# A change to a kernel

A Trainium2 kernel in raw Bass. Each change is traced through the code before it is run; then its result is given, and at the end why.

## The inputs

From the reference program:

~~~python
D_MODEL = 1024
BATCH = 1
SEQ = 256
DEPTH = 1
CTX_LEN = 256
GRID_W = 64
N_MIXERS = 2
EPS = 1e-6
N_MOD = 6
HG_EXPAND = 128
HG_HEADS = D_MODEL // HG_EXPAND
HG_DV = D_MODEL // HG_HEADS
HG_CHUNK = 64
N_HG_PROJ = 5
POOL_WINDOWS = (2, 4, 8, 16)
POOL_GROUPS = len(POOL_WINDOWS)
POOL_GDIM = D_MODEL // POOL_GROUPS
N_EXPERTS = 16
N_EXPERT_GROUPS = 4
EXPERTS_PER_GROUP = N_EXPERTS // N_EXPERT_GROUPS
TOP_K = 2
D_EXPERT = 256
DEPTH_2 = 4
CHUNK = 64
N_MIXERS_2 = 3
N_RET = (DEPTH_2 + 2) // 3
N_CONV = (DEPTH_2 + 1) // 3
N_SB = DEPTH_2 // 3
RET_HEADS = 4
RET_DK = D_MODEL // RET_HEADS
RET_DV = 2 * D_MODEL // RET_HEADS
ROPE_BASE = 10000.0
CONV_WIDTH = 31
SB_HEADS = 16
SB_DH = D_MODEL // SB_HEADS
SB_BLOCK = 128
D_FF = 4 * D_MODEL
_drawn_inputs = setup_inputs
def setup_inputs(seed=0):
    out = dict(first_inputs(seed))
    for name, value in second_inputs(seed + 1).items():
        if name != "x":
            out[name + "_2"] = value
    return out
def setup_inputs(seed=0):
    import zlib
    import numpy as np
    out = dict(_drawn_inputs(seed))
    spreads = {}
    factors = {'ctx': 3.501,
     'c_ctx': 4.236,
     'hg_lb_fwd': 2.786,
     'hg_lb_bwd': 2.729,
     'ret_q_norm_2': 3.88,
     'ret_k_norm_2': 3.925,
     'ret_gn_w_2': 4.004,
     'ret_gn_b_2': 7.964,
     'conv_pw1_b_2': 8.0,
     'conv_dw_b_2': 5.817,
     'conv_ln_w_2': 5.491,
     'conv_ln_b_2': 8.0,
     'conv_pw2_b_2': 7.091,
     'sb_q_norm_2': 8.0,
     'sb_k_norm_2': 26.847,
     'final_norm_2': 8.208}
    for name, (base, spread) in spreads.items():
        noise = np.random.default_rng([zlib.crc32(name.encode()), seed]).standard_normal(out[name].shape)
        drawn = base * np.exp(spread * noise) if base else spread * noise
        out[name] = __import__('jax').numpy.asarray(drawn.astype(out[name].dtype))
    for name, factor in factors.items():
        out[name] = (out[name] * factor).astype(out[name].dtype)
    return out
~~~

## The kernel

This version passes the check below. Parts that the changes do not touch are left out, as marked.

~~~python
from contextlib import ExitStack
import concourse.bass as bass
from concourse import mybir
F32 = mybir.dt.float32
F32R = mybir.dt.float32r
I32 = mybir.dt.int32
ALU = mybir.AluOpType
ACT = mybir.ActivationFunctionType
AX = mybir.AxisListType.X
# ... lines 10 to 16 stand in the diff
C_END = 1792
C_RET, C_COS, C_SIN, C_SB, C_LT = 1792, 3328, 3584, 3840, 4224
# ... lines 19 to 31 left out
class Signal:
# ... lines 33 to 41 left out
    def at(self, *event):
        return self.sem, self.table[event] if self.counted else 1
    def last(self):
        return self.sem, self.n
class Landed:
# ... lines 47 to 51 left out
    def all(self, n):
        return self.sem, 16 * n
class Banks:
# ... lines 55 to 57 left out
    def hold(self, pe, bank, *use):
        for name, value in self.freed.get(self.now.get(bank), ()):
            pe.wait_ge(self.signals[name].sem, value)
        self.now[bank] = use
        self.place[use] = bank
        return bank
    def next(self, pe, group, *use):
        k = self.turn.get(group, 0)
        self.turn[group] = k + 1
        return self.hold(pe, group[k % len(group)], *use)
    def of(self, *use):
        return self.place.get(use, 0)
# ... lines 70 to 75 stand in the diff
        items.append((w[128 * k0:128 * (k0 + nk), n0:n0 + nn].rearrange("(k p) n -> p k n", p=128), nk, nn))
    def cols(w, n0, count):
        for j in range(count):
            plan(w, 0, 8, n0 + 256 * j, 256)
    def rows(w, nk, n0=0):
# ... lines 81 to 87 stand in the diff
        cols(wi, 2048 + 1024 * (u % 2) + 256 * (u // 2), 1)
    def mark(name):
        base[name] = len(items)
# ... lines 91 to 93 left out
    for c in range(2):
        plan(wi, 0, 4, 1024 + 512 * c, 512)
# ... lines 96 to 108 stand in the diff
            plan(I["moe_w_gate"][0, e], 0, 8, 0, 256)
            plan(I["moe_w_up"][0, e], 0, 8, 0, 256)
# ... lines 111 to 140 left out
    rows(I["sb_w_in_2"][0], 8, 2048)
    rows(I["sb_w_out_2"][0], 8)
# ... lines 143 to 149 stand in the diff
        sb = lambda n, s, d=F32: ctx.enter_context(nc.sbuf_tensor(n, s, d))
        values = table.setdefault("values", {})
# ... lines 152 to 155 left out
        prj, trn, mm = signal("pe_project"), signal("pe_transpose"), signal("pe_product")
        whi_, ahi, aps, act = signal("act_weight_hi"), signal("act_hi"), signal("act_evacuate"), signal("act_other")
        wlv, vlo, vps, xr, vec = (signal("dve_weight_lo"), signal("dve_lo"), signal("dve_evacuate"),
# ... lines 159 to 161 left out
        first, rows, xin, consts = (Landed(sem(n)) for n in ("first_landed", "rows_landed", "x_landed", "consts_landed"))
# ... lines 163 to 166 left out
        banks = Banks(signals, table.setdefault("place", {}), table.setdefault("freed", {}))
        bank = [ctx.enter_context(nc.psum_tensor(f"bank{i}", [128, 512], F32)) for i in range(8)]
        X = [sb(f"X{i}", [128, D])[:, :] for i in range(2)]
        raw = [sb(f"raw{i}", [128, 2048]) for i in range(NR)]
        whi = [sb(f"whi{i}", [128, 2048], F32R) for i in range(NS)]
        wlo = [sb(f"wlo{i}", [128, 2048], F32R) for i in range(NS)]
        HH, HL = sb("HH", [128, 4096], F32R), sb("HL", [128, 4096], F32R)
        YH, YL = sb("YH", [128, 2048], F32R), sb("YL", [128, 2048], F32R)
        CST = sb("CST", [128, C_END])
        PRM = sb("PRM", [128, 540])
        SM = sb("SM", [128, 256])
        CS = sb("CS", [128, 32], F32R)
        ARENA = sb("ARENA", [128, 14848])
        RBC = sb("RBC", [128, 256])
        MR = sb("MR", [4, 512])
        G1B, G2B = sb("G1B", [128, D]), sb("G2B", [128, D])
        ar = lambda o, n: ARENA[:, o:o + n]
        ident, ones, blk = CST[:, 0:128], CST[:, 128:256], CST[:, 256:384]
        f32 = lambda ap: ap.bitcast(F32)
# ... lines 186 to 192 stand in the diff
            r = 0
            for what, n in group:
# ... lines 195 to 198 left out
        prm = lambda name, i, n=1: PRM[:, col[name] + i:col[name] + i + n]
        XC = [ar(12000 + 1024 * i, 1024) for i in range(2)]
        H8 = [eight(h[:, 0:2048]) for h in (HH, HL)]
        H16 = [eight(h[:, :]) for h in (HH, HL)]
        HX, HC = [h[:, :, 0:256] for h in H16], [h[:, :, 256:512] for h in H16]
        Y8 = [eight(h[:, :]) for h in (YH, YL)]
        eps = SM[:, 0:1]
# ... lines 206 to 212 stand in the diff
        MODT = SM[:, 80:144].rearrange("p (v t) -> p v t", t=16)
        TM = SM[:, 208:224]
        slot = {0: 0, 1: 1, 3: 2, 4: 3}
        MRS = [MR[:, :], ar(6000, 512)[0:4, :]]
        MS = SM[:, 224:256]
        sh1 = MODT[:, 0, :].rearrange("p (t v) -> p v t", v=2)
        sh2 = MODT[:, 2, :].rearrange("p (t v) -> p v t", v=2)[:, 0, :]
        rbc2 = twice(RBC[:, :])
        LB, LB1 = SM[:, 18:34], SM[:, 34:50]
        QO = eight(ar(0, 2048))
# ... lines 223 to 225 left out
        QE, KE = two(ar(10240, 512)), two(ar(10752, 512))
        QI_ = [two(ar(11264, 512)), two(ar(14336, 512))]
# ... lines 228 to 236 stand in the diff
        rw = RW.rearrange("p (k e) -> p k e", k=8)
        sg, cmb = z(0, 32), z(1, 32)
# ... lines 239 to 243 left out
        RQK = [ar(2048 * s, 2048).rearrange("p (h m n) -> p h m n", h=4, m=2) for s in range(2)]
# ... lines 245 to 262 left out
        BQK = [eight(ar(2048 * s, 2048)) for s in range(2)]
# ... lines 264 to 278 left out
        def sync_program(sp):
            def load(i):
                if i >= len(items):
# ... lines 282 to 288 stand in the diff
                for what, n in PARAMS[k]:
                    ap = I[what]
                    if what == "conv_dw_w_2":
                        src = ap.rearrange("o w (t p) -> (o w t) p", p=128)[124 * (k - 3):124 * (k - 2), :]
                        sp.dma_start(dst[r:r + n, :], src).then_inc(*landed())
                    elif what in ("sb_q_norm_2", "sb_k_norm_2"):
                        sp.dma_start(dst[r:r + 1, 0:64], ap).then_inc(*landed())
                        sp.dma_start(dst[r:r + 1, 64:128], ap).then_inc(*landed())
                    elif len(ap.shape) == 1:
                        sp.dma_start(dst[r:r + n, :], ap.rearrange("(t p) -> t p", p=128)).then_inc(*landed())
# ... lines 299 to 342 left out
            sp.dma_start(FN, I["final_norm_2"].rearrange("(o n) -> o n", o=1).to_broadcast([128, 1024])).then_inc(*finl())
            for i in range(2):
                sp.wait_ge(*vec.at("final", i))
                sp.dma_start(out[0, 128 * i:128 * i + 128, :], XN[i]).then_inc(s_out, 16)
            sp.wait_ge(s_out, 32)
        def tensor_program(pe):
            state = {"next": 0}
            def take():
# ... lines 351 to 361 stand in the diff
                return pe.matmul(ps, ll, rh, start=False, stop=stop)
            def proj_b(use, acts=None, n=256, ready=None):
                a = acts or H8
                bs = [banks.next(pe, RING, "b", use, m) for m in range(n // 256)]
                i, w = take()
                for k in range(8):
                    if ready is not None and k % 2 == 0:
                        pe.wait_ge(*(vlo, plo)[k // 2 % 2].at("n", ready, k // 2))
                    for m in range(2):
                        ps = bank[bs[m]][:, 0:512] if n == 512 else bank[bs[0]][:, 256 * m:256 * m + 256]
                        c = slice(128 * m, 128 * m + 128)
                        begin = k == 0 and (m == 0 or n == 512)
                        ah, al = a[0][:, k, 0:n], a[1][:, k, 0:n]
                        pe.matmul(ps, w[0][:, k, c], ah, start=begin, stop=False, skip_group_check=True)
                        pe.matmul(ps, w[0][:, k, c], al, start=False, stop=False, skip_group_check=True)
                        x = pe.matmul(ps, w[1][:, k, c], ah, start=False, stop=k == 7, skip_group_check=True)
                x.then_inc(*prj("item", i))
                prj.also("b", use)
# ... lines 380 to 402 left out
            def rms_rows(stage):
                banks.hold(pe, 0, "rms", stage)
                pe.wait_ge(*vec.at("rstd", stage))
                for i in range(2):
                    x = pe.matmul(bank[0][:, 128 * i:128 * i + 128], ST[:, 8 + i:9 + i].to_broadcast([128, 128]), ident,
                                  start=True, stop=True)
                x.then_inc(*mm("rms", stage))
            def norm(stage, xs, before=None, late=False):
                for q in range(4):
                    if before is not None:
                        pe.wait_ge(*xr.at("x", before, q // 2))
                        pe.wait_ge(*xr.at("x", before, 2 + q // 2))
                    b = banks.next(pe, RING, "norm", stage, q)
                    for m in range(2):
                        for i in range(2):
                            k = 2 * q + m
                            x = pe.transpose(bank[b][:, 256 * m + 128 * i:256 * m + 128 * i + 128],
                                             xs[i][:, 128 * k:128 * k + 128], ident)
# ... lines 421 to 444 stand in the diff
                        x = pe.transpose(bank[b][:, 4 * k:4 * k + 4], mr[:, 128 * k:128 * k + 128], ident[0:4, 0:4])
                else:
                    x = pe.matmul(bank[b][:, :], CST[0:4, C_SEL:C_SEL + 128], mr, start=True, stop=True)
                x.then_inc(*trn("mod_cols", c))
# ... lines 449 to 455 stand in the diff
                        q = 2 * h + j
                        x = pe.matmul(bank[b][:, 128 * q:128 * q + 128], KE[:, h, s], QE[:, h, s], start=True, stop=True)
# ... lines 458 to 464 stand in the diff
                    x.then_inc(*trn("kdt", u, h))
            def unit_state(u):
                p, d = u // 2, u % 2
# ... lines 468 to 481 stand in the diff
                            if c % 2 != odd:
# ... lines 483 to 487 left out
                x.then_inc(*mm("state", u))
            def unit_out(u):
# ... lines 490 to 495 left out
                for h in range(2):
# ... lines 497 to 502 left out
                    for n, c in enumerate(order):
                        x = pe.matmul(bank[0][:, 256 * h + 64 * c:256 * h + 64 * c + 64], SA[:, h, n, :],
# ... lines 505 to 525 stand in the diff
                    for half in range(2):
# ... lines 527 to 535 left out
                        x.then_inc(*prj("item", i))
                    prj.also("v", c)
# ... lines 538 to 563 stand in the diff
            def moe():
                norm("moe", X, "hg")
# ... lines 566 to 568 left out
                pe.wait_ge(*router.all(3))
# ... lines 570 to 772 left out
            ffn(3)
# ... lines 774 to 792 stand in the diff
            def sum_squares(xs, stage, at=0):
                for q in range(4):
                    square_half(xs[q // 2][:, 512 * (q % 2):512 * (q % 2) + 512], at + q, stage)
# ... lines 796 to 807 stand in the diff
                    m, h = q // 2, q % 2
                    square_half(X[m][:, 512 * h:512 * h + 512], q, stage)
            def unit_gate(u):
                p, d = u // 2, u % 2
                ac.wait_ge(*prj.at("b", ("z", u)))
                if u:
                    ac.wait_ge(*trn.at("kdt", u - 1, 1))
# ... lines 815 to 823 left out
                for h in range(2):
                    q = 8 * d + 2 * p + h
                    ac.activation(tmp[:, h, :], tmp[:, h, :], ACT.Ln, scale=LB1[:, q:q + 1],
                                  bias=LB[:, q:q + 1]).then_inc(*act("logf", u, h))
            def unit_vec(u):
                d = u % 2
                last = 63 if d == 0 else 0
# ... lines 831 to 836 left out
                ac.activation(KE, tmp[:, :, 0:256], ACT.Exp, scale=-1.0).then_inc(*act("ke", u))
# ... lines 838 to 840 left out
                ac.activation(tmp[:, :, 256:512], tmp[:, :, 256:512], ACT.Exp, scale=-1.0).then_inc(*act("kd", u))
            def hgrn():
                ac.wait_ge(*vps.at("columns", 0))
# ... lines 844 to 868 stand in the diff
                for j in range(4):
                    take()
                    ac.wait_ge(*prj.at("b", ("q", j)))
                    b = banks.of("b", ("q", j), 0)
# ... lines 873 to 879 stand in the diff
                    for m in (1, 3):
                        ac.copy(VT[:, m, 512 * c:512 * c + 512], bank[m][:, :]).then_inc(*aps("v", c, m))
                        banks.free(("v", c, m), aps)
# ... lines 883 to 926 stand in the diff
                take()
# ... lines 928 to 931 left out
                for q in range(8):
                    ac.wait_ge(*mm.at("combine", q))
                    b = q % 4
                    ac.copy(CB[:, 2 * q:2 * q + 2, :], bank[b][:, :]).then_inc(*aps("combine", q))
# ... lines 936 to 1099 left out
            def stick():
# ... lines 1101 to 1123 left out
                for q in (1, 3):
                    m, h = q // 2, q % 2
                    ac.wait_ge(*prj.at("acc", ("sb", "v"), q))
                    ac.activation(VS[:, m, 512 * h:512 * h + 512], bank[q][:, :], ACT.Identity,
                                  scale=ST[:, 8 + m:9 + m]).then_inc(*aps("v", "sb", q))
# ... lines 1129 to 1173 left out
            ffn(3)
            rstd("final")
# ... lines 1176 to 1191 stand in the diff
            def columns(k):
                _, n, off = pt[k]
                b = banks.of("columns", k)
                ve.wait_ge(*trn.at("columns", k))
                ve.tensor_copy(PRM[:, off:off + n], bank[b][:, 0:n]).then_inc(*vps("columns", k))
                banks.free(("columns", k), vps)
            def rstd(stage, before, at=0):
                ve.wait_ge(*act.at("x2", before, at + 3))
                p = ST[:, at:at + 4].rearrange("p (i h) -> p i h", h=2)
                ve.tensor_tensor(ST[:, 10:12], p[:, :, 0], p[:, :, 1], ADD).then_inc(*vec("mean2", stage))
                ve.wait_ge(*act.at("rms", stage))
                ve.reciprocal(ST[:, 8:10], ST[:, 12:14]).then_inc(*vec("rstd", stage))
            def rms_rows(stage, before, at=0):
                rstd(stage, before, at)
                ve.wait_ge(*mm.at("rms", stage))
                ve.tensor_copy(RBC[:, :], bank[0][:, 0:256]).then_inc(*vps("rms", stage))
                banks.free(("rms", stage), vps)
                ve.wait_ge(*vps.last())
            def norm(stage, scale, shift, dst, before, at=0, late=False, ft_free=None):
# ... lines 1211 to 1214 left out
                def low_part(q):
                    kk = slice(2 * q, 2 * q + 2)
                    ve.wait_ge(*ahi.at("n", stage, q))
                    ve.tensor_tensor(dst[1][:, kk, :], FT[:, kk, :], f32(dst[0][:, kk, :]), SUB).then_inc(
                        *vlo("n", stage, q))
# ... lines 1220 to 1230 left out
                            x.then_inc(*vps("ft", stage, q))
# ... lines 1232 to 1264 left out
                    ve.tensor_copy(TM, bank[b][:, 0:16]).then_inc(*vps("mod_cols", c))
# ... lines 1266 to 1276 left out
                    ve.tensor_tensor(g, g, bank[b][:, :], ADD).then_inc(*vps("mod_cols", c))
# ... lines 1278 to 1316 left out
            def unit_scores(u):
                d = u % 2
                b = banks.of("scores", u)
                ve.wait_ge(*mm.at("scores", u))
                m = CST[:, (C_MF, C_MB)[d]:(C_MF, C_MB)[d] + 128].bitcast(I32)
                mb = m.rearrange("p (q n) -> p q n", q=1).to_broadcast([128, 4, 128])
                ve.copy_predicated(SC[d].rearrange("p (q n) -> p q n", q=4), mb,
                                   bank[b][:, :].rearrange("p (q n) -> p q n", q=4)).then_inc(*vps("scores", u))
                banks.free(("scores", u), vps)
                b = banks.of("kdt", u, 1)
                ve.wait_ge(*trn.at("kdt", u, 1))
                ve.tensor_copy(KDT[:, 1, :, :], bank[b][:, :]).then_inc(*vps("kdt", u))
                banks.free(("kdt", u, 1), vps)
            def unit_state(u):
                d = u % 2
                order = [0, 1, 2] if d == 0 else [3, 2, 1]
                bs = [banks.of("state", u, n) for n in range(3)]
# ... lines 1334 to 1338 left out
                for n, c in enumerate(order):
                    for h in range(2):
                        b, o = (bs[2], 256 * h + 128 * (n // 2)) if c % 2 else (bs[h], 128 * (n + 1))
                        ve.wait_ge(vec.sem, vec.n - 1)
                        ve.scalar_tensor_tensor(SA[:, h, n + 1, :], SA[:, h, n, :],
                                                DEC[:, 8 * d + 4 * h + c:8 * d + 4 * h + c + 1], bank[b][:, o:o + 128],
                                                MUL, ADD).then_inc(*vec("state", u))
                for n in range(3):
                    banks.free(("state", u, n), vec)
            def hgrn():
# ... lines 1349 to 1367 stand in the diff
                    own(ve.tensor_tensor(mx, a0, a1, ALU.max))
                    ve.tensor_tensor(e0, a0, mx, SUB).then_inc(*vec())
                    ve.tensor_tensor(e1, a1, mx, SUB).then_inc(*vec("lb_max", d))
                    ve.wait_ge(*act.at("lb", d))
                    own(ve.tensor_tensor(mx, e0, e1, ADD))
# ... lines 1373 to 1380 stand in the diff
                for c in range(2):
                    take(2)
                    ve.wait_ge(*prj.at("v", c))
                    for m in (0, 2):
                        ve.tensor_copy(VT[:, m, 512 * c:512 * c + 512], bank[m][:, :]).then_inc(*vps("v", c, m))
                        banks.free(("v", c, m), vps)
# ... lines 1387 to 1424 stand in the diff
                vi = v.rearrange("p g (i j) -> p g i j", j=1).to_broadcast([128, g, n, n])
                vj = v.rearrange("p g (i j) -> p g i j", i=1).to_broadcast([128, g, n, n])
# ... lines 1427 to 1564 left out
                    ve.tensor_tensor(PP, bank[b][:, 0:384], RM[:, h, :], MUL).then_inc(*vps("scores", st, h))
# ... lines 1566 to 1587 left out
                        ve.tensor_tensor(YT[:, s, :], YT[:, s, :], SGT[:, s, :], MUL).then_inc(*vec("gated", st, h, jj))
# ... lines 1589 to 1732 left out
            ve.wait_ge(*vec.last())
            ve.wait_ge(*finl.all(1))
# ... lines 1735 to 1748 stand in the diff
        tensor_program(nc.tensor)
# ... lines 1750 to 1796 left out
    for _ in range(2):
# ... lines 1798 to 1807 left out
~~~

## The check

Each version is built for the chip and then run in the instruction-level simulator with its race detector on. The run must end, and the outputs must be finite and agree with the reference within bounds. A version can fail by a data race, a semaphore race, a deadlock, NaN or inf, wrong values, a read of memory that it has not written, or a refusal by the build. The simulator fills memory that was never written with NaN and refuses most reads of bytes that still belong to an earlier tile. The race detector takes semaphore waits and drains, with what follows from them, as order. Queue order serves between TensorE's matmuls and transposes, except in the row-tile case below; on another engine it does not order a compute instruction's write after an earlier compute instruction's read, whatever the distance. It also counts as data races, when nothing orders them, two engines on one PSUM bank and 32-partition quadrant, reads included; two matmuls from different row tiles of one tiling mode into one bank and quadrant; and two Pool instructions in which different Q7 cores both read or both write the same 16 partitions, the cores being counted from each operand's start partition. A wait on an engine's compute instruction covers its earlier compute instructions. Most reads of SBUF or PSUM bytes last written under another tensor's name are refused, padding included.

## Change 1, to the kernel above

~~~diff
--- before.py
+++ after.py
@@ -10,7 +10,6 @@
 MUL, ADD, SUB = ALU.mult, ALU.add, ALU.subtract
 D = 1024
 EPS = 1e-6
-NRAW = 8
 NEG = -1e30
 NR, NS = 3, 4
 C_ID, C_ONE, C_BLK, C_SEL, C_MF, C_MB, C_RF, C_RB = 0, 128, 256, 384, 512, 640, 768, 1280
@@ -70,6 +69,9 @@
     def free(self, use, *signals):
         self.freed[use] = [(s.name, s.n) for s in signals]
 RING, SIDE = (4, 5, 6, 7), (1, 2, 3)
+UNIT_TILES = [[("mod", 5)], [("mod", 6)], [("mod", 7)], [("gate", 0)], [("mod", 8)], [("gate", 1)],
+              [("mod", 9), ("gate", 2)], [("mod", 10), ("gate", 3), ("mod", 11)]]
+READ_OUT = {3: 0, 5: 1, 7: 2}
 def weights(I):
     items, base = [], {}
     def plan(w, k0, nk, n0, nn):
@@ -81,7 +83,9 @@
         for j in range(nk // 2):
             plan(w, 2 * j, 2, n0, 1024)
     wm, wi = I["w_mod"][0], I["hg_w_in"][0]
+    whole = set()
     def mod(c):
+        whole.update((len(items), len(items) + 1))
         plan(wm, 0, 4, 512 * c, 512)
         plan(wm, 4, 4, 512 * c, 512)
     def gate(u):
@@ -96,13 +100,15 @@
         plan(wi, 4, 4, 1024 + 512 * c, 512)
     gate(0)
     gate(1)
+    mod(4)
     for u in range(8):
-        mod(4 + u)
         if u < 6:
             gate(u + 2)
-        else:
-            cols(wi, 4096 + 256 * (u - 6), u - 5)
-    cols(wi, 4864, 1)
+        for what, n in UNIT_TILES[u]:
+            if what == "mod":
+                mod(n)
+            else:
+                cols(wi, 4096 + 256 * n, 1)
     rows(I["hg_w_out"][0], 8)
     for e in range(17):
         if e < 16:
@@ -143,7 +149,7 @@
     ffn(2)
     ret(1)
     ffn(3)
-    return items, base
+    return items, base, whole
 def build(nc, I, out, table):
     with ExitStack() as ctx:
         sem = lambda n: ctx.enter_context(nc.semaphore(n))
@@ -186,7 +192,9 @@
         two = lambda ap: ap.rearrange("p (m n) -> p m n", m=2)
         eight = lambda ap: ap.rearrange("p (k n) -> p k n", k=8)
         twice = lambda ap: ap.rearrange("p (m n) -> p m n", m=1).to_broadcast([128, 2, 256])
-        items, base = weights(I)
+        items, base, whole = weights(I)
+        split_items = [i for i in range(len(items)) if i not in whole]
+        turn_of = {i: n for n, i in enumerate(split_items)}
         wlow = lambda i: wlv.at("w", i)
         col, pt, at = {}, [], 0
         for k, group in enumerate(PARAMS):
@@ -206,7 +214,7 @@
         RW, RB, LT = ar(12544, 128), ar(12672, 16), SM[:, 176:192]
         XN = [ar(1024 * i, 1024) for i in range(2)]
         TMPA = [XN[1][:, 512 * i:512 * i + 512] for i in range(2)]
-        FT = eight(ar(2048, 2048))
+        FT, FTC = eight(ar(2048, 2048)), eight(ar(8192, 2048))
         ST = SM[:, 160:176]
         cs = SM[:, 2:18].rearrange("p (v k) -> p k v", v=2)
         CSv = CS[:, :].rearrange("p (k v) -> p k v", v=4)
@@ -228,9 +236,9 @@
         SA = ar(11776, 1024).rearrange("p (h i n) -> p h i n", h=2, i=4)
         SC = [ar(12800 + 512 * i, 512) for i in range(2)]
         kd2 = two(ar(13824, 512))
-        SG = eight(ar(10240, 2048))
         DEC = SM[:, 144:160]
-        SQ, RS = eight(ar(6144, 2048)), eight(ar(8192, 2048))
+        HSQ, HSG = ar(9216, 512), ar(9728, 512)
+        HRS = SM[:, 50:54]
         FG = ar(11520, 1024)
         CB = ar(4352, 4096).rearrange("p (e n) -> p e n", e=16)
         z = lambda k, n=16: ar(8448 + 64 * k, n)
@@ -282,7 +290,7 @@
                     return
                 src, nk, nn = items[i]
                 if i >= NR:
-                    sp.wait_ge(*(prj.at("item", i - NR) if i - NR < NRAW else wlow(i - NR)))
+                    sp.wait_ge(*(prj.at("item", i - NR) if i - NR in whole else wlow(i - NR)))
                 sp.dma_start(raw[i % NR][:, :].rearrange("p (k n) -> p k n", k=nk), src).then_inc(s_ld[i % NR], 16)
             def load_rows(k, landed):
                 r, dst = 0, pt[k][0]
@@ -351,11 +359,11 @@
                 i = state["next"]
                 state["next"] += 1
                 nk = items[i][1]
-                if i < NRAW:
+                if i in whole:
                     pe.wait_ge(s_ld[i % NR], 16 * (i // NR + 1))
                     return i, [raw[i % NR][:, :].rearrange("p (k n) -> p k n", k=nk)]
                 pe.wait_ge(*wlow(i))
-                return i, [w[i % NS][:, :].rearrange("p (k n) -> p k n", k=nk) for w in (whi, wlo)]
+                return i, [w[turn_of[i] % NS][:, :].rearrange("p (k n) -> p k n", k=nk) for w in (whi, wlo)]
             def mm3(ps, lh, ll, rh, rl, start, stop):
                 pe.matmul(ps, lh, rh, start=start, stop=False)
                 pe.matmul(ps, lh, rl, start=False, stop=False)
@@ -421,24 +429,21 @@
                     x.then_inc(*trn("norm", stage, q))
                 if not late:
                     rms_rows(stage)
-            def mod_rows(c, group):
-                b = banks.next(pe, group, "mod_rows", c)
+            def mod_rows(c):
+                b = banks.next(pe, SIDE, "mod_rows", c) if c < 4 else banks.hold(pe, 3, "mod_rows", c)
                 if c == 0:
                     pe.wait_ge(*vec.at("cs"))
                 for half in range(2):
-                    i, w = take()
+                    i, (w,) = take()
                     for k in range(4):
-                        for r in range(len(w)):
-                            lhs = CSv[:, 4 * half + k, :]
-                            x = pe.matmul(bank[b][0:4, :], lhs if len(w) == 2 else f32(lhs), w[r][:, k, :],
-                                          start=half == 0 and k == 0 and r == 0,
-                                          stop=half == 1 and k == 3 and r == len(w) - 1)
+                        x = pe.matmul(bank[b][0:4, :], f32(CSv[:, 4 * half + k, :]), w[:, k, :], start=half == 0 and k == 0,
+                                      stop=half == 1 and k == 3)
                     x.then_inc(*prj("item", i))
                 prj.also("mod_rows", c)
-            def mod_cols(c, group):
+            def mod_cols(c):
                 which = c // 2
                 mr = MRS[c % 2] if c < 4 else MR[:, :]
-                b = banks.next(pe, group, "mod_cols", c)
+                b = banks.next(pe, SIDE, "mod_cols", c) if c < 4 else banks.hold(pe, 1, "mod_cols", c)
                 pe.wait_ge(*(act if c < 4 else vec).at("mod_rows", c))
                 if which in slot:
                     for k in range(4):
@@ -449,7 +454,7 @@
             def unit_scores(u):
                 d = u % 2
                 pe.wait_ge(*vec.at("qe", u))
-                b = banks.next(pe, SIDE, "scores", u)
+                b = banks.hold(pe, 1, "scores", u)
                 for h in range(2):
                     for j in range(2):
                         s = slice(128 * j, 128 * j + 128)
@@ -458,7 +463,7 @@
                 x.then_inc(*mm("scores", u))
                 pe.wait_ge(*vec.at("kd", u))
                 for h in range(2):
-                    b = banks.next(pe, SIDE, "kdt", u, h)
+                    b = banks.hold(pe, 2 + h, "kdt", u, h)
                     for i in range(4):
                         src = (kd2[:, h, 0:128], kd2[:, h, 128:256], tmp[:, h, 256:384], tmp[:, h, 384:512])[i]
                         x = pe.transpose(bank[b][:, 128 * i:128 * i + 128], src, ident)
@@ -468,14 +473,14 @@
                 order = [0, 1, 2] if d == 0 else [3, 2, 1]
                 pe.wait_ge(*aps.at("kdt", u))
                 pe.wait_ge(*vps.at("kdt", u))
-                bs = [banks.next(pe, SIDE, "state", u, h) for h in range(2)]
+                bs = [banks.hold(pe, 1 + h, "state", u, h) for h in range(2)]
                 for h in range(2):
                     hc = slice(128 * (2 * p + h), 128 * (2 * p + h) + 128)
                     for i in range(2):
                         pe.matmul(bank[bs[h]][:, 0:128], KDT[:, h, 2 + i, :], VT[:, 2 + i, hc], start=i == 0, stop=i == 1)
                 for odd in range(2):
                     if odd:
-                        bs.append(banks.next(pe, SIDE, "state", u, 2))
+                        bs.append(banks.hold(pe, 3, "state", u, 2))
                     for h in range(2):
                         hc = slice(128 * (2 * p + h), 128 * (2 * p + h) + 128)
                         for n, c in enumerate(order):
@@ -505,21 +510,41 @@
                                       QI_[d][:, h, 64 * c:64 * c + 64], start=False,
                                       stop=d == 1 and h == 1 and n == 3, skip_group_check=True)
                 x.then_inc(*mm("out", u))
+            def sums(p, b):
+                banks.hold(pe, b, "hg_sums", p)
+                pe.wait_ge(*act.at("hg_sq", p))
+                for h in range(2):
+                    for t in range(2):
+                        x = pe.matmul(bank[b][:, 2 * h + t:2 * h + t + 1], HSQ[:, 256 * h + 128 * t:256 * h + 128 * t + 128],
+                                      ones[:, 0:1], start=True, stop=True)
+                x.then_inc(*mm("hg_sums", p))
+            def spread(p, b):
+                banks.hold(pe, b, "hg_spread", p)
+                pe.wait_ge(*vec.at("hg_scales", p))
+                for h in range(2):
+                    for t in range(2):
+                        n = 2 * h + t
+                        x = pe.matmul(bank[b][:, 128 * n:128 * n + 128], HRS[:, n:n + 1].to_broadcast([128, 128]), ident,
+                                      start=True, stop=True)
+                x.then_inc(*mm("hg_spread", p))
             def hgrn():
                 pe.wait_ge(*first.all(9))
                 columns(0)
-                for c in range(5):
-                    if c < 4:
-                        mod_rows(c, RING)
-                    if c:
-                        mod_cols(c - 1, RING)
+                mod_rows(0)
                 pe.wait_ge(*xin.all(4))
-                norm("hg_x", X)
-                pe.wait_ge(*consts.all(1))
+                norm("hg_x", X, late=True)
+                mod_rows(1)
+                mod_cols(0)
+                rms_rows("hg_x")
+                mod_rows(2)
+                mod_cols(1)
+                norm("hg_c", XC, late=True)
+                mod_rows(3)
+                mod_cols(2)
+                rms_rows("hg_c")
+                mod_cols(3)
                 for j in range(4):
                     proj_b(("q", j), H16, 256, "hg_x" if j == 0 else None)
-                    if j == 0:
-                        norm("hg_c", XC)
                 pe.wait_ge(*vlo.at("n", "hg_c", 2))
                 pe.wait_ge(*plo.at("n", "hg_c", 3))
                 for c in range(2):
@@ -538,26 +563,35 @@
                 pe.wait_ge(*rows.all(16))
                 for k in range(1, 5):
                     columns(k)
+                pe.wait_ge(*consts.all(1))
                 proj_b(("z", 0), H16, 512)
                 proj_b(("z", 1), H16, 512)
-                g = 0
+                mod_rows(4)
+                mod_cols(4)
                 for u in range(8):
                     unit_scores(u)
-                    mod_rows(4 + u, SIDE)
                     unit_state(u)
                     if u < 6:
                         proj_b(("z", u + 2), H16, 512)
-                    else:
-                        for _ in range(u - 5):
-                            proj_b(("g", g), H16)
-                            g += 1
-                    mod_cols(4 + u, SIDE)
+                    if u in READ_OUT:
+                        sums(READ_OUT[u], 1)
+                    last = None
+                    for what, n in UNIT_TILES[u][:2 if u == 6 else 1]:
+                        if what == "mod":
+                            mod_rows(n)
+                            last = n
+                        else:
+                            proj_b(("g", n), H16)
                     unit_out(u)
-                for j in range(4):
-                    pe.wait_ge(*act.at("hg_sq", j))
-                    banks.hold(pe, j, "hg_ms", j)
-                    pe.matmul(bank[j][:, :], ones, SQ[:, 2 * j:2 * j + 2, :], start=True, stop=True).then_inc(*mm("hg_ms", j))
+                    if u in READ_OUT:
+                        spread(READ_OUT[u], 2)
+                    if last is not None:
+                        mod_cols(last)
                 proj_b(("g", 3), H16)
+                mod_rows(11)
+                sums(3, 4)
+                mod_cols(11)
+                spread(3, 5)
                 for j in range(4):
                     pe.wait_ge(*vlo.at("hg_y", j))
                     proj_a("hg", Y8, 2 * j, j == 0, j == 3)
@@ -774,19 +808,20 @@
             assert state["next"] == len(items)
         def scalar_program(ac):
             state = {"next": 0}
-            def split(i):
-                if i >= len(items):
+            def split(n):
+                if n >= len(split_items):
                     return
+                i = split_items[n]
                 ac.wait_ge(s_ld[i % NR], 16 * (i // NR + 1))
-                if i - NS >= NRAW:
-                    ac.wait_ge(*prj.at("item", i - NS))
-                ac.copy(whi[i % NS][:, :], raw[i % NR][:, :]).then_inc(*whi_("w", i))
+                if n >= NS:
+                    ac.wait_ge(*prj.at("item", split_items[n - NS]))
+                ac.copy(whi[n % NS][:, :], raw[i % NR][:, :]).then_inc(*whi_("w", i))
             def take(n=1):
                 for _ in range(n):
                     i = state["next"]
                     state["next"] += 1
-                    if i >= NRAW:
-                        split(i + NS - 1)
+                    if i not in whole:
+                        split(turn_of[i] + NS - 1)
             def square_half(x, n, stage=None):
                 ac.wait_ge(*act.last())
                 ac.activation(XN[0][:, 0:512], x, ACT.Square, accum_out=ST[:, n:n + 1]).then_inc(*act("x2", stage, n))
@@ -796,12 +831,12 @@
             def rstd(stage):
                 ac.wait_ge(*vec.at("mean2", stage))
                 ac.activation(ST[:, 12:14], ST[:, 10:12], ACT.Sqrt, bias=eps, scale=1.0 / D).then_inc(*act("rms", stage))
-            def norm(stage, dst, shifted=False, late=False):
+            def norm(stage, dst, shifted=False, late=False, ft=FT):
                 if not late:
                     rstd(stage)
                 for q in range(4):
                     ac.wait_ge(*(vec if shifted else vps).at("ft", stage, q))
-                    ac.copy(dst[0][:, 2 * q:2 * q + 2, :], FT[:, 2 * q:2 * q + 2, :]).then_inc(*ahi("n", stage, q))
+                    ac.copy(dst[0][:, 2 * q:2 * q + 2, :], ft[:, 2 * q:2 * q + 2, :]).then_inc(*ahi("n", stage, q))
             def add_out(stage):
                 for q in (0, 2, 1, 3):
                     ac.wait_ge(*xr.at("x", stage, q))
@@ -844,25 +879,26 @@
                 ac.activation(SM[:, 2:18], prm("c", 0, 16), ACT.Silu).then_inc(*act("silu"))
                 ac.wait_ge(*act.last())
                 ac.copy(CSv[:, :, 0:2], cs).then_inc(*act("cs"))
-                for c in range(5):
-                    if c < 4:
-                        take(2)
-                        ac.wait_ge(*prj.at("mod_rows", c))
-                        if c >= 2:
-                            ac.wait_ge(*trn.at("mod_cols", c - 2))
-                        b = banks.of("mod_rows", c)
-                        ac.copy(MRS[c % 2], bank[b][0:4, :]).then_inc(*act("mod_rows", c))
-                        banks.free(("mod_rows", c), act)
-                    if c == 3:
-                        split(NRAW)
-                        split(NRAW + 1)
-                    if c == 1:
+                for c in range(4):
+                    take(2)
+                    ac.wait_ge(*prj.at("mod_rows", c))
+                    if c >= 2:
+                        ac.wait_ge(*trn.at("mod_cols", c - 2))
+                    b = banks.of("mod_rows", c)
+                    ac.copy(MRS[c % 2], bank[b][0:4, :]).then_inc(*act("mod_rows", c))
+                    banks.free(("mod_rows", c), act)
+                    if c == 0:
                         ac.wait_ge(*xin.all(4))
                         sum_squares(X, "hg_x")
+                        rstd("hg_x")
+                    if c == 1:
+                        sum_squares(XC, "hg_c", 4)
                     if c == 2:
-                        sum_squares(XC, "hg_c", 4)
-                norm("hg_x", HX, shifted=True)
-                split(NRAW + 2)
+                        rstd("hg_c")
+                split(0)
+                norm("hg_x", HX, shifted=True, late=True)
+                split(1)
+                split(2)
                 for d in range(2):
                     ac.wait_ge(*vec.at("lb_max", d))
                     ac.activation(SM[:, 58:74], SM[:, 58:74], ACT.Exp).then_inc(*act("lb", d))
@@ -873,7 +909,7 @@
                     ac.activation(QO[:, 2 * j:2 * j + 2, :], bank[b][:, :], ACT.Silu).then_inc(*aps("q", j))
                     banks.free(("b", ("q", j), 0), aps)
                     if j == 0:
-                        norm("hg_c", HC, shifted=True)
+                        norm("hg_c", HC, shifted=True, late=True, ft=FTC)
                 for c in range(2):
                     take(2)
                     ac.wait_ge(*prj.at("v", c))
@@ -883,44 +919,48 @@
                 take()
                 unit_gate(0)
                 unit_vec(0)
-                take()
-                g = 0
+                take(3)
+                def squares(p):
+                    ac.wait_ge(*vps.at("hg_out", p))
+                    ac.activation(HSQ, QO[:, 2 * p:2 * p + 2, :], ACT.Square).then_inc(*act("hg_sq", p))
+                def silu_gate(p):
+                    b = banks.of("b", ("g", p), 0)
+                    ac.wait_ge(*prj.at("b", ("g", p)))
+                    ac.activation(HSG, bank[b][:, :], ACT.Silu).then_inc(*aps("g", p))
+                    banks.free(("b", ("g", p), 0), aps)
+                def scales(p):
+                    ac.wait_ge(*vec.at("hg_mean", p))
+                    ac.activation(HRS, HRS, ACT.Sqrt).then_inc(*act("hg_scales", p))
+                def high(p):
+                    s = slice(2 * p, 2 * p + 2)
+                    ac.wait_ge(*vec.at("hg_y", p))
+                    ac.copy(Y8[0][:, s, :], QO[:, s, :]).then_inc(*ahi("hg_y", p))
                 for u in range(8):
+                    p = READ_OUT.get(u)
                     ac.wait_ge(*trn.at("kdt", u, 0))
                     b = banks.of("kdt", u, 0)
                     ac.copy(KDT[:, 0, :, :], bank[b][:, :]).then_inc(*aps("kdt", u))
                     banks.free(("kdt", u, 0), aps)
-                    take()
                     if u < 7:
                         unit_gate(u + 1)
-                    take()
-                    take(1 if u < 6 else u - 5)
+                    if p is not None:
+                        ac.wait_ge(*mm.at("state", u))
+                        squares(p)
                     if u < 7:
                         unit_vec(u + 1)
-                ac.wait_ge(*vps.at("hg_out", 3))
-                for j in range(4):
-                    s = slice(2 * j, 2 * j + 2)
-                    ac.activation(SQ[:, s, :], QO[:, s, :], ACT.Square).then_inc(*act("hg_sq", j))
-                take()
-                def silu_gate(j):
-                    b = banks.of("b", ("g", j), 0)
-                    ac.wait_ge(*prj.at("b", ("g", j)))
-                    ac.activation(SG[:, 2 * j:2 * j + 2, :], bank[b][:, :], ACT.Silu).then_inc(*aps("g", j))
-                    banks.free(("b", ("g", j), 0), aps)
-                for j in range(3):
-                    silu_gate(j)
-                for j in range(4):
-                    ac.wait_ge(*mm.at("hg_ms", j))
-                    ac.activation(RS[:, 2 * j:2 * j + 2, :], bank[j][:, :], ACT.Sqrt, bias=eps,
-                                  scale=1.0 / 128).then_inc(*aps("hg_ms", j))
-                    banks.free(("hg_ms", j), aps)
-                for j in range(4):
-                    s = slice(2 * j, 2 * j + 2)
-                    if j == 3:
-                        silu_gate(3)
-                    ac.wait_ge(*vec.at("hg_y", j))
-                    ac.copy(Y8[0][:, s, :], QO[:, s, :]).then_inc(*ahi("hg_y", j))
-                    take()
+                    if u < 6:
+                        take()
+                    take(sum(2 if what == "mod" else 1 for what, n in UNIT_TILES[u]))
+                    if p is not None:
+                        silu_gate(p)
+                        scales(p)
+                        high(p)
+                squares(3)
+                silu_gate(3)
+                scales(3)
+                take(2)
+                high(3)
+                take(2)
                 add_out("hg")
             def moe():
                 norm("moe", H8, shifted=True)
@@ -1176,16 +1216,18 @@
             assert state["next"] == len(items)
         def vector_program(ve):
             state = {"next": 0}
-            def split(i):
-                if i < len(items):
+            def split(n):
+                if n < len(split_items):
+                    i = split_items[n]
                     ve.wait_ge(*whi_.at("w", i))
-                    ve.tensor_tensor(wlo[i % NS][:, :], raw[i % NR][:, :], f32(whi[i % NS][:, :]), SUB).then_inc(*wlv("w", i))
+                    ve.tensor_tensor(wlo[n % NS][:, :], raw[i % NR][:, :], f32(whi[n % NS][:, :]), SUB).then_inc(
+                        *wlv("w", i))
             def take(n=1):
                 for _ in range(n):
                     i = state["next"]
                     state["next"] += 1
-                    if i >= NRAW:
-                        split(i + NS - 1)
+                    if i not in whole:
+                        split(turn_of[i] + NS - 1)
             def own(ins):
                 ins.then_inc(*vec())
                 ve.wait_ge(*vec.last())
@@ -1349,19 +1391,53 @@
                 columns(0)
                 ve.wait_ge(*act.at("cs"))
                 ve.tensor_tensor(CSv[:, :, 2:4], cs, f32(CSv[:, :, 0:2]), SUB).then_inc(*vec("cs"))
-                for c in range(5):
-                    take(2 if c < 4 else 0)
-                    if c == 3:
-                        split(NRAW)
-                    if c:
-                        mod_cols(c - 1)
+                def normalized(v):
+                    stage, ft = (("hg_x", FT), ("hg_c", FTC))[v]
+                    rms_rows(stage, stage, 4 * v)
+                    for q in range(4):
+                        b = banks.of("norm", stage, q)
+                        ve.wait_ge(*trn.at("norm", stage, q))
+                        ve.tensor_tensor(ft[:, 2 * q:2 * q + 2, :], two(bank[b][:, :]), rbc2, MUL).then_inc(
+                            *vps("hat", stage, q))
+                        banks.free(("norm", stage, q), vps)
+                def modulated(v, q):
+                    stage, ft = (("hg_x", FT), ("hg_c", FTC))[v]
+                    for k in (2 * q, 2 * q + 1):
+                        ve.tensor_scalar(ft[:, k, :], ft[:, k, :], MS[:, 8 * v + k:8 * v + k + 1], sh1[:, v, k:k + 1], MUL,
+                                         ADD).then_inc(*vec("ft", stage, q))
+                def low_part(v, q):
+                    stage, ft, dst = (("hg_x", FT, HX), ("hg_c", FTC, HC))[v]
+                    kk = slice(2 * q, 2 * q + 2)
+                    ve.wait_ge(*ahi.at("n", stage, q))
+                    ve.tensor_tensor(dst[1][:, kk, :], ft[:, kk, :], f32(dst[0][:, kk, :]), SUB).then_inc(
+                        *vlo("n", stage, q))
+                take(2)
+                normalized(0)
+                take(2)
+                mod_cols(0)
+                take(2)
+                mod_cols(1)
+                take(2)
+                normalized(1)
+                mod_cols(2)
+                mod_cols(3)
                 for v in range(2):
                     sc = MODT[:, 1, :].rearrange("p (t v) -> p v t", v=2)[:, v, :]
                     own(ve.scalar_tensor_tensor(MS[:, 8 * v:8 * v + 8], sc, 1.0, prm("norm1_g", 0, 8), ADD, MUL))
-                split(NRAW + 1)
-                norm("hg_x", MS[:, 0:8], sh1[:, 0, :], HX, "hg_x")
-                split(NRAW + 2)
-                ve.wait_ge(*consts.all(1))
+                modulated(0, 0)
+                split(0)
+                modulated(0, 1)
+                low_part(0, 0)
+                modulated(0, 2)
+                modulated(0, 3)
+                low_part(0, 2)
+                split(1)
+                for q in range(4):
+                    modulated(1, q)
+                split(2)
+                take()
+                low_part(1, 0)
+                low_part(1, 2)
                 for d, name in enumerate(("hg_lb_fwd", "hg_lb_bwd")):
                     a0, a1 = prm(name, 0, 8), prm(name, 8, 8)
                     mx, e0, e1 = SM[:, 50:58], SM[:, 58:66], SM[:, 66:74]
@@ -1373,8 +1449,6 @@
                     own(ve.reciprocal(mx, mx))
                     own(ve.tensor_tensor(LB[:, 8 * d:8 * d + 8], e0, mx, MUL))
                     own(ve.tensor_tensor(LB1[:, 8 * d:8 * d + 8], e1, mx, MUL))
-                take()
-                norm("hg_c", MS[:, 8:16], sh1[:, 1, :], HC, "hg_c", 4, ft_free="hg_x")
                 for d in range(2):
                     own(ve.memset(SC[d], 0.0))
                 take(3)
@@ -1387,38 +1461,73 @@
                 for k in range(1, 5):
                     columns(k)
                 take()
+                ve.wait_ge(*consts.all(1))
                 unit_vec(0)
                 take()
-                for u in range(8):
-                    unit_scores(u)
-                    take(2)
-                    c = 4 + u
+                def mod_row(c):
                     b = banks.of("mod_rows", c)
                     ve.wait_ge(*prj.at("mod_rows", c))
                     ve.wait_ge(*trn.at("mod_cols", c - 1))
                     ve.tensor_copy(MR[:, :], bank[b][0:4, :]).then_inc(*vec("mod_rows", c))
                     banks.free(("mod_rows", c), vec)
+                def mean(p):
+                    b = banks.of("hg_sums", p)
+                    ve.wait_ge(*mm.at("hg_sums", p))
+                    ve.tensor_scalar(HRS, bank[b][:, 0:4], 1.0 / 128, EPS, MUL, ADD).then_inc(*vec("hg_mean", p))
+                    banks.free(("hg_sums", p), vec)
+                def gated(p):
+                    y = QO[:, 2 * p:2 * p + 2, :]
+                    ve.wait_ge(*aps.at("g", p))
+                    ve.scalar_tensor_tensor(y, y, prm("hg_gnorm", 0), two(HSG), MUL, MUL).then_inc(*vec())
+                def scales(p):
+                    ve.wait_ge(*act.at("hg_scales", p))
+                    ve.reciprocal(HRS, HRS).then_inc(*vec("hg_scales", p))
+                def scaled(p):
+                    y, b = slice(2 * p, 2 * p + 2), banks.of("hg_spread", p)
+                    ve.wait_ge(*mm.at("hg_spread", p))
+                    ve.tensor_tensor(QO[:, y, :], QO[:, y, :], two(bank[b][:, :]), MUL).then_inc(*vec("hg_y", p))
+                    banks.free(("hg_spread", p), vec)
+                    ve.wait_ge(*ahi.at("hg_y", p))
+                    ve.tensor_tensor(Y8[1][:, y, :], QO[:, y, :], f32(Y8[0][:, y, :]), SUB).then_inc(*vlo("hg_y", p))
+                def out_rows(p):
+                    ve.wait_ge(*mm.at("out", 2 * p + 1))
+                    ve.tensor_copy(QO[:, 2 * p:2 * p + 2, :], bank[0][:, :]).then_inc(*vps("hg_out", p))
+                    banks.free(("hg_out", p), vps)
+                take(2)
+                mod_row(4)
+                mod_cols(4)
+                for u in range(8):
+                    p = READ_OUT.get(u)
+                    unit_scores(u)
                     unit_state(u)
-                    take(1 if u < 6 else u - 5)
                     if u < 7:
                         unit_vec(u + 1)
-                    mod_cols(c)
+                    if p is not None:
+                        mean(p)
+                    if u < 6:
+                        take()
+                    tiles = UNIT_TILES[u][:2 if u == 6 else 1]
+                    take(sum(2 if what == "mod" else 1 for what, n in tiles))
+                    if tiles[0][0] == "mod":
+                        mod_row(tiles[0][1])
+                    if p is not None:
+                        scales(p)
                     if u % 2:
-                        p = u // 2
-                        ve.wait_ge(*mm.at("out", u))
-                        ve.tensor_copy(QO[:, 2 * p:2 * p + 2, :], bank[0][:, :]).then_inc(*vps("hg_out", p))
-                        banks.free(("hg_out", p), vps)
-                take()
-                for j in range(4):
-                    s = slice(2 * j, 2 * j + 2)
-                    ve.wait_ge(*aps.at("hg_ms", j))
-                    own(ve.reciprocal(RS[:, s, :], RS[:, s, :]))
-                    own(ve.scalar_tensor_tensor(QO[:, s, :], QO[:, s, :], prm("hg_gnorm", 0), RS[:, s, :], MUL, MUL))
-                    ve.wait_ge(*aps.at("g", j))
-                    ve.tensor_tensor(QO[:, s, :], QO[:, s, :], SG[:, s, :], MUL).then_inc(*vec("hg_y", j))
-                    ve.wait_ge(*ahi.at("hg_y", j))
-                    ve.tensor_tensor(Y8[1][:, s, :], QO[:, s, :], f32(Y8[0][:, s, :]), SUB).then_inc(*vlo("hg_y", j))
-                    take()
+                        out_rows(u // 2)
+                    if p is not None:
+                        gated(p)
+                        scaled(p)
+                    if tiles[0][0] == "mod":
+                        mod_cols(tiles[0][1])
+                take(3)
+                mod_row(11)
+                mean(3)
+                mod_cols(11)
+                gated(3)
+                scales(3)
+                take(2)
+                scaled(3)
+                take(2)
                 add_out("hg", gate=G1B)
             def rank(dst, v, n, tie, c1, c2):
                 g = v.shape[1]
@@ -1735,14 +1844,14 @@
             for i in range(2):
                 ve.scalar_tensor_tensor(XN[i], X[i][:, :], ST[:, 8 + i:9 + i], FN, MUL, MUL).then_inc(*vec("final", i))
         def pool_program(po):
-            def norm(stage, dst):
+            def norm(stage, dst, ft=FT):
                 for q in (1, 3):
                     kk = slice(2 * q, 2 * q + 2)
                     po.wait_ge(*ahi.at("n", stage, q))
-                    po.tensor_tensor(dst[1][:, kk, :], FT[:, kk, :], f32(dst[0][:, kk, :]), SUB).then_inc(
+                    po.tensor_tensor(dst[1][:, kk, :], ft[:, kk, :], f32(dst[0][:, kk, :]), SUB).then_inc(
                         *plo("n", stage, q))
             norm("hg_x", HX)
-            norm("hg_c", HC)
+            norm("hg_c", HC, FTC)
             for stage in ("moe", ("ret", 0), ("ffn", 0), "conv", ("ffn", 1), "sb", ("ffn", 2), ("ret", 1), ("ffn", 3)):
                 norm(stage, H8)
         sync_program(nc.sync)
~~~

### Trace

1. Diff in order.
   - NRAW goes. UNIT_TILES, READ_OUT and the set `whole` (both items of every mod) arrive.
   - Item order: mod(4) follows gate(1), then per unit gate(u+2) and UNIT_TILES[u].
   - `split_items`/`turn_of` index the whi/wlo slots (NS=4). Raw slots stay i % 3.
   - FTC at ARENA 8192..10239. SG, SQ and RS go. HSQ 9216..9727, HSG 9728..10239, HRS SM 50..53.
   - `load` waits on prj for a whole item, otherwise on wlow.
   - PE: mod_rows/mod_cols use fixed banks 3 and 1 from c=4. Scores take bank 1, kdt 2 and 3, state 1, 2, 3. `sums` and `spread` are new, and the front part is reordered.
   - ACT: split by turn, squares/silu_gate/scales/high, and `take(3)` before the unit loop.
   - DVE: normalized/modulated/low_part, mean/gated/scales/scaled/out_rows. Pool: FTC for hg_c.

2. Item numbers. Four mods give items 0..7, as NRAW = 8 was. PE takes q as four items (one `take` per `proj_b`): 8..11. v is two plans for each of two c: 12..15. Then gate0 = 16, gate1 = 17, mod4 = 18,19, gate2 = 20, mod5 = 21,22, gate3 = 23, mod6 = 24,25, gate4 = 26, mod7 = 27,28, gate5 = 29, g0 = 30. Split turns: item 8 is n=0, 15 is n=7, 16 is 8, 17 is 9, 20 is 10, 23 is 11, 26 is 12. The printed ACT takes agree: 8 + 4 + 4 + 1 cover 0..16, and `take(3)` covers 17, 18, 19.

3. Low-part slots. PE reads `w[turn_of[i] % NS]`, and both split writers use n % NS. ACT waits on prj of `split_items[n - NS]` before the overwrite, and DVE waits on whi. For n=4 (item 12) slot 0 is freed by item 8. Slot reuse closes on those waits.

4. Hat values: does `modulated` read FT before the hats landed? The hats increment vps, and the `own` around MS waits on vec for a later DVE compute instruction. mod_cols(0) to (3) lie between the FT hats and `modulated`, each with a vps increment whose result is then used. Their inner waits are left out, but the wait in `own` covers the earlier hats.

5. sum_squares writes XN[0][:, 0:512] (ARENA 0..511), later QO. ACT's rstd waits on `mean2`, which DVE issues after `act.at("x2", before, at + 3)`. That covers the ACT writes for both streams. FTC ends at 10239, just below QE at 10240. Closed among the printed names.

6. Early lookahead, with raw slots NR=3. ACT take of 15 runs split(10), item 20. Load 20 needs wlow(17), which is n=9, split in the preceding take of 14. ACT also waits on prj of item 14, which PE reaches in v c=1. The v banks are freed by the c=0 evacuation. It moves on.

7. ACT take of 16 runs split(11), item 23. Load 21 needs `prj.at("item", 18)`, and load 22 needs prj of 19, because both are whole. PE reaches them in z0, z1, mod_rows(4). z0 and z1 take two RING banks each, last held by columns that DVE frees. mod_rows(4) holds bank 3, whose v use ACT has evacuated. mod_rows(4) needs nothing later from ACT. Load 23 needs wlow(20), given by DVE's take of 15. So item 23 lands, and this lookahead closes.

8. ACT then runs unit_gate(0), unit_vec(0) and `take(3)`. Item 17 has turn 9, so `split(turn_of[i] + NS - 1)` is split(12), item 26. Its first line is `ac.wait_ge(s_ld[i % NR], 16 * (i // NR + 1))`: s_ld[2] >= 16*9 = 144. Can item 26 land?
   - SP issues loads by index. Load 24 goes to raw[0], last holding item 21 of mod5. As 21 is in `whole`, it waits on `prj.at("item", 21)`.
   - Load 25 waits on prj of 22. Load 26 stands behind both and itself needs wlow(23).
   The split therefore needs PE to have finished mod5.

9. Where is mod5 on PE? After mod_cols(4), unit u=0 runs `unit_scores(0)`, `unit_state(0)`, `proj_b(("z", 2), ...)`, then mod_rows(5). `unit_state` begins with `pe.wait_ge(*aps.at("kdt", u))`. The only increment for u=0 is ACT's `ac.copy(KDT[:, 0, :, :], bank[b][:, :]).then_inc(*aps("kdt", u))`, inside `for u in range(8)`, after `take(3)`.

10. Can any party break the circle? ACT waits for item 26 to land. SP waits at load 24 for PE on item 21. PE waits in unit_state(0) for ACT's kdt copy, which follows the first wait on ACT's queue. The Trainium skill's overview says each engine has its own instruction stream and synchronises only through semaphores, and its PSUM page calls the ScalarE queue strict FIFO. The copy cannot pass the wait. DVE cannot help: its take of 17 waits on whi of item 26. The loader body around `load` is left out, so that 26 stands behind 24 there is likely, not shown. Before the change items 18.. were split, so raw freed on wlow alone and PE progress did not gate the third gate ahead. The circle is therefore new and holds on every schedule.

11. Remaining places: the DVE read-out. In the loop, for u=3, the order is scales(0), out_rows(1), gated(0), scaled(0). `gated` writes QO with `.then_inc(*vec())` and no wait. `scaled` waits on `mm.at("hg_spread", p)`, and PE's spread waits only for its bank and on `vec.at("hg_scales", p)`, both incremented before gated. So scaled reads QO with nothing ordering it after gated. The Trainium skill's vector page says the DRAIN does not make a same-engine read after write safe. This is a race, but it stands in u=3. At the end, gated(3) precedes scales(3), so the spread wait covers it.

12. HRS shares SM 50..53 with mx. The last mx reads run under `own`, which waits, and mean comes much later. Sums writes four columns with start=True, each complete by itself, so cleared written-bits lose nothing.

13. Weighing: the ring of ACT, SP and PE closes in unit 0 and needs no timing. The QO race in unit 3 lies behind it and is never reached. The forecast is a hang at ACT's `take(3)`, with s_ld[2] short of 144.

Verdict before the run: it deadlocks (chance of passing: 4 in 100).

### Result

The version deadlocked.

~~~text
DeadlockException: Deadlock detected!
simulate(): machine quiescent with 73 timeline(s) still parked — deadlock:
  core 0 I-108: parked on SemWait { wait: SyncWait { sync_type: semaphore, id:
~~~

## Trying a fix

The message is cut and ties I-108 to no line. Steps 8 to 10 find a real ring, but an earlier one stops the run. The change put DVE's `take()` for item 8 before the lower-bound loop. It waits for ACT's copy of item 11, while ACT takes item 8 only after `vec.at("lb_max", d)`. Behind it, `split(turn_of[i] + NS - 1)` reaches over whole items: 17 asks for 26, as step 8 says, and in unit 7 item 41 asks for 46, whose load needs mod11, behind a spread awaiting ACT's scales. A repair must put the bounds first, look ahead NR raw items, and hold ACT's last three takes until after unit 7, as on DVE. `gated` needs step 11's wait.

~~~diff
--- before.py
+++ after.py
@@ -821,6 +821,6 @@
                     i = state["next"]
                     state["next"] += 1
-                    if i not in whole:
-                        split(turn_of[i] + NS - 1)
+                    if i >= split_items[0]:
+                        split(turn_of.get(i + NR, len(split_items)))
             def square_half(x, n, stage=None):
                 ac.wait_ge(*act.last())
@@ -951,9 +951,10 @@
                     if u < 6:
                         take()
-                    take(sum(2 if what == "mod" else 1 for what, n in UNIT_TILES[u]))
+                    take(sum(2 if what == "mod" else 1 for what, n in UNIT_TILES[u][:2 if u == 6 else 1]))
                     if p is not None:
                         silu_gate(p)
                         scales(p)
                         high(p)
+                take(3)
                 squares(3)
                 silu_gate(3)
@@ -1227,6 +1228,6 @@
                     i = state["next"]
                     state["next"] += 1
-                    if i not in whole:
-                        split(turn_of[i] + NS - 1)
+                    if i >= split_items[0]:
+                        split(turn_of.get(i + NR, len(split_items)))
             def own(ins):
                 ins.then_inc(*vec())
@@ -1436,7 +1437,4 @@
                     modulated(1, q)
                 split(2)
-                take()
-                low_part(1, 0)
-                low_part(1, 2)
                 for d, name in enumerate(("hg_lb_fwd", "hg_lb_bwd")):
                     a0, a1 = prm(name, 0, 8), prm(name, 8, 8)
@@ -1450,4 +1448,7 @@
                     own(ve.tensor_tensor(LB[:, 8 * d:8 * d + 8], e0, mx, MUL))
                     own(ve.tensor_tensor(LB1[:, 8 * d:8 * d + 8], e1, mx, MUL))
+                take()
+                low_part(1, 0)
+                low_part(1, 2)
                 for d in range(2):
                     own(ve.memset(SC[d], 0.0))
@@ -1479,5 +1480,5 @@
                     y = QO[:, 2 * p:2 * p + 2, :]
                     ve.wait_ge(*aps.at("g", p))
-                    ve.scalar_tensor_tensor(y, y, prm("hg_gnorm", 0), two(HSG), MUL, MUL).then_inc(*vec())
+                    own(ve.scalar_tensor_tensor(y, y, prm("hg_gnorm", 0), two(HSG), MUL, MUL))
                 def scales(p):
                     ve.wait_ge(*act.at("hg_scales", p))
~~~

Item 17 now splits 20, 23 splits 26 after mod5, and 27 splits 30 once PE has used 27, which needs nothing later from ACT. In the tail, 42 and 43 split 45 and 46 after the spread of pair 2. Both engines still take 48 items before `add_out`. The bounds no longer wait on item 11. Left-out bodies remain the risk: an arena name under FTC, HSQ or HSG, or YH and YL still in use in unit 3. A pass is more likely than not. Chance of passing: 66 in 100.

The patched version passed the check.

The pass confirms that the patched version completes and agrees with the reference; it was not run on a chip. It removes the lower-bound ring and the later lookahead rings, giving up some split lookahead. No hunk was run alone. "A repair must" is too strong: another lookahead bound would serve, and the takes of items 42 and 43 need only to follow `scales(2)`, since their splits need items 42 and 43 consumed. `own` also adds a wait after `gated(3)` that the later spread already covers.

## Why change 1 failed

Each engine meets its waits in order, so two engines hang when each waits for an increment that the other issues only after its own wait. Before the change, the lower-bound block stood ahead of DVE's `take()` and `norm("hg_c", ...)`, which protected these lines. For the later rings: item i may be split only where PE can consume the whole items up to i - 3 without anything later from the engine that splits. A chip would hang too: the waits can never be met.

The trace in hindsight. The right outcome was reached by a later cause. No step traced the lower-bound waits; that omission decided the miss.

Step 13 is false: "a hang at ACT's `take(3)`, with s_ld[2] short of 144". ACT parks earlier, at `vec.at("lb_max", 0)`. For the same reason "It moves on" in step 6 and "So item 23 lands" in step 7 are false of this run; the waits those steps list are counted correctly. The circle of steps 8 to 10 recounts correctly, but the failing run never reaches it. Its load order rests on a partly left-out loader. Step 10 is wrong that before the change PE progress did not gate the third gate ahead: load 26 needed `wlow(23)`, and the split of item 23 waited on `prj.at("item", i - NS)`, item 19. The circle is new all the same, since nothing then waited for PE to finish mod5 there.

Step 4 closes on the wait in `own`, and the patched version, which runs the same lines, passed.

The QO race of step 11 is not reached either. The patched version does not have it, since `own` makes DVE wait for `gated` before `scaled`.

To carry over. When work is reordered on two engines, write each engine's waits in order from the start of the changed section and match every pair before following lookahead slots further on. Here DVE's `take()` moved ahead of the increment that ACT needed first.
